# A change to a kernel

A Trainium2 kernel in Tile. Each change is traced through the code before it is run; then its result is given, and at the end why.

## The inputs

From the reference program:

~~~python
D_MODEL = 2048
BATCH = 1
SEQ = 256
DEPTH = 1
CHUNK = 64
Q_BLOCK = 128
N_MEM = 256
SB_HEADS = 8
SB_HEAD_DIM = 128
DSA_HEADS = 8
DSA_HEAD_DIM = 128
IDX_HEADS = 8
IDX_HEAD_DIM = 64
DSA_TOPK_MAX = 256
MEM_HEADS = 4
MEM_HEAD_DIM = 256
N_BRANCH = 3
SB_W = SB_HEADS * SB_HEAD_DIM
DSA_W = DSA_HEADS * DSA_HEAD_DIM
MEM_W = MEM_HEADS * MEM_HEAD_DIM
BRANCH_WIDTH = 1024
IDX_Q_W = IDX_HEADS * IDX_HEAD_DIM
GATE_W = N_BRANCH * D_MODEL
D_IN = 3 * SB_W + 3 * DSA_W + MEM_W + IDX_Q_W + IDX_HEAD_DIM + IDX_HEADS + GATE_W
D_FF = 5504
CONV_WIDTH = 3
ROPE_THETA = 10000.0
NORM_EPS = 1e-6
kernel_name = "hybrid_sb_dsa_mem_convffn_block"
_drawn_inputs = setup_inputs
def setup_inputs(seed: int = 0) -> dict:
    key = jax.random.key(seed)
    ks = jax.random.split(key, 20)
    f32 = jnp.float32
    nrm = lambda k, shape, s: jax.random.normal(k, shape, f32) * s
    gain = lambda k, shape: 1.0 + 0.02 * jax.random.normal(k, shape, f32)
    offset = jax.random.randint(ks[2], (BATCH, 1), 0, 64, dtype=jnp.int32) * CHUNK
    positions = offset + jnp.arange(SEQ, dtype=jnp.int32)[None, :]
    return {
        "x": nrm(ks[0], (BATCH, SEQ, D_MODEL), 1.0),
        "mem": nrm(ks[1], (BATCH, N_MEM, D_MODEL), 1.0),
        "positions": positions,
        "attn_norm": gain(ks[3], (DEPTH, D_MODEL)),
        "mem_norm": gain(ks[4], (DEPTH, D_MODEL)),
        "w_in": nrm(ks[5], (DEPTH, D_MODEL, D_IN), D_MODEL ** -0.5),
        "b_gate": nrm(ks[6], (DEPTH, GATE_W), 0.02),
        "dsa_q_norm": gain(ks[7], (DEPTH, DSA_HEAD_DIM)),
        "dsa_k_norm": gain(ks[8], (DEPTH, DSA_HEAD_DIM)),
        "mem_q_norm": gain(ks[9], (DEPTH, MEM_HEAD_DIM)),
        "mem_k_norm": gain(ks[10], (DEPTH, MEM_HEAD_DIM)),
        "w_mem_kv": nrm(ks[11], (DEPTH, D_MODEL, 2 * MEM_W), D_MODEL ** -0.5),
        "w_branch": nrm(ks[12], (DEPTH, N_BRANCH, BRANCH_WIDTH, D_MODEL), BRANCH_WIDTH ** -0.5),
        "w_out": nrm(ks[13], (DEPTH, D_MODEL, D_MODEL), D_MODEL ** -0.5),
        "ffn_norm": gain(ks[14], (DEPTH, D_MODEL)),
        "w_up": nrm(ks[15], (DEPTH, D_MODEL, 2 * D_FF), D_MODEL ** -0.5),
        "conv_w": nrm(ks[16], (DEPTH, CONV_WIDTH, 2 * D_FF), CONV_WIDTH ** -0.5),
        "conv_b": nrm(ks[17], (DEPTH, 2 * D_FF), 0.02),
        "w_down": nrm(ks[18], (DEPTH, D_FF, D_MODEL), D_FF ** -0.5),
    }
def setup_inputs(seed=0):
    import zlib
    import numpy as np
    out = dict(_drawn_inputs(seed))
    spreads = {}
    factors = {'attn_norm': 3.13,
     'mem_norm': 8.0,
     'b_gate': 8.0,
     'dsa_q_norm': 8.0,
     'dsa_k_norm': 8.0,
     'mem_q_norm': 8.0,
     'mem_k_norm': 8.0,
     'ffn_norm': 3.916,
     'conv_b': 4.083}
    for name, (base, spread) in spreads.items():
        noise = np.random.default_rng([zlib.crc32(name.encode()), seed]).standard_normal(out[name].shape)
        drawn = base * np.exp(spread * noise) if base else spread * noise
        out[name] = __import__('jax').numpy.asarray(drawn.astype(out[name].dtype))
    for name, factor in factors.items():
        out[name] = (out[name] * factor).astype(out[name].dtype)
    return out
~~~

## The kernel

This version passes the check below. Parts that the changes do not touch are left out, as marked.

~~~python
import math
from contextlib import ExitStack
import concourse.bass as bass
import concourse.tile as tile
from concourse import mybir
from concourse.masks import make_identity
from concourse._compat import with_exitstack
F32 = mybir.dt.float32
F32R = mybir.dt.float32r
BF16 = mybir.dt.bfloat16
I32 = mybir.dt.int32
AF = mybir.ActivationFunctionType
ALU = mybir.AluOpType
AX = mybir.AxisListType
P = 128
D = 2048
T = 256
M = 256
KD = D // P
# ... lines 20 to 26 stand in the diff
ATTN_G, MEM_G, FFN_G, B_GATE, CONV_W, CONV_B, MQ_G, MK_G, N_PRM = 0, 16, 32, 48, 96, 354, 440, 442, 444
TWO_PI = 2.0 * math.pi
C1 = 3217.0 / 512.0
C2 = round((TWO_PI - C1) * 2.0 ** 27) / 2.0 ** 27
# ... lines 31 to 41 stand in the diff
    wraw = ctx.enter_context(tc.tile_pool(name="wraw", bufs=4))
# ... lines 43 to 88 stand in the diff
    nc.scalar.dma_start(pos_i, pos)
    inv_sb = const.tile([P, 96], F32, name="inv_sb")
    nc.scalar.dma_start(inv_sb, bcast_rows(inv, 96))
    gqk_sb = const.tile([P, 2, P], F32, name="gqk_sb")
    nc.scalar.dma_start(gqk_sb, bcast_rows(gqk, 2 * P))
    ident = const.tile([P, P], F32, name="ident")
    make_identity(nc, ident)
    ident_bf = const.tile([P, P], BF16, name="ident_bf")
    nc.gpsimd.tensor_copy(ident_bf, ident)
    smask = const.tile([P, P], BF16, name="smask")
# ... lines 99 to 110 stand in the diff
    nc.vector.tensor_scalar_mul(hb, prm_sb[:, B_GATE:B_GATE + 48], 0.5)
    def rsqrt(pool, v, n):
        y = pool.tile([P, n], F32, name="rs_y")
        t = pool.tile([P, n], F32, name="rs_t")
        nc.vector.tensor_scalar(y.bitcast(I32), v.bitcast(I32), -0.5, 1597463007.0, op0=ALU.mult, op1=ALU.add)
        for _ in range(3):
            nc.vector.scalar_tensor_tensor(t, y, -0.5, v, op0=ALU.mult, op1=ALU.mult)
# ... lines 118 to 134 stand in the diff
        for tt in range(2):
            nc.tensor.transpose(pb[:, tt * P:(tt + 1) * P], r[:, tt:tt + 1].to_broadcast([P, P]), ident)
        o = pool.tile([P, T], F32, name=name)
# ... lines 138 to 164 stand in the diff
        mv = h8("mv").rearrange("p (m c) -> p m c", c=1024)
        def heads256(ps, g0, dst, b0, r=None, r2=None):
            for tt in range(2):
# ... lines 168 to 174 stand in the diff
                    nc.vector.tensor_scalar(v, ss, r2[:, tt:tt + 1], 1.0 / 256, op0=ALU.mult, op1=ALU.mult)
                    nc.vector.tensor_scalar_add(v, v, EPS)
                else:
                    nc.vector.tensor_scalar(v, ss, 1.0 / 256, EPS, op0=ALU.mult, op1=ALU.add)
                y = rsqrt(sp, v, 2)
                if r is not None:
# ... lines 181 to 187 stand in the diff
                    nc.tensor.transpose(pt[:, b * P:(b + 1) * P], nat[:, b * P:(b + 1) * P], ident)
                pv = pt.rearrange("p (h d t) -> p h d t", h=2, d=2)
# ... lines 190 to 215 stand in the diff
        def softmax_tail(e, seg, sums):
            r = sp.tile([P, 2], F32, name="rsum")
            nc.vector.reciprocal(r, sums)
            for tt, (a, b) in enumerate(seg):
                nc.vector.tensor_scalar(e[:, a:b], e[:, a:b], r[:, tt:tt + 1], None, op0=ALU.mult)
# ... lines 221 to 261 stand in the diff
        for tt in range(2):
            nc.vector.tensor_scalar(ang[:, tt * 96:(tt + 1) * 96], inv_sb, posf[:, tt:tt + 1], None, op0=ALU.mult)
        n_ = tp.tile([P, 192], F32, name="n_", bufs=1)
        nh = tp.tile([P, 192], F32, name="nh", bufs=1)
        nl = tp.tile([P, 192], F32, name="nl", bufs=1)
        nc.vector.tensor_scalar(n_, ang, 1.0 / TWO_PI, MAGIC, op0=ALU.mult, op1=ALU.add)
        nc.vector.tensor_scalar_add(n_, n_, -MAGIC)
# ... lines 269 to 271 left out
        for c_, m_ in ((C1, nh), (C1, nl), (C2, nh), (C2, nl), (C3, n_)):
            nc.vector.scalar_tensor_tensor(ang, m_, -c_, ang, op0=ALU.mult, op1=ALU.add)
        sh, ch, ab = nh, nl, n_
        nc.scalar.activation(sh, ang, AF.Sin, scale=0.5)
# ... lines 276 to 284 left out
        for i, nm in enumerate(("q", "k")):
            tb = tp.tile([P, 2, 4, 64], F32, name="tab_" + nm, bufs=1)
            for tt in range(2):
                g1, g2 = gqk_sb[:, i, 0:64], gqk_sb[:, i, 64:128]
                nc.vector.tensor_mul(tb[:, tt, 0, :], g1, cs[:, tt, 0:64])
                nc.vector.tensor_mul(tb[:, tt, 1, :], g2, sn[:, tt, 0:64])
                nc.vector.tensor_mul(tb[:, tt, 2, :], g2, cs[:, tt, 0:64])
# ... lines 292 to 298 stand in the diff
            def v(i):
                return tmp[:, i, :w].rearrange("p (h d) -> p h d", d=half)
            x1, x2 = src[:, :, 0:half], src[:, :, half:2 * half]
            nc.vector.tensor_mul(v(0), x1, b(c1))
            nc.vector.tensor_mul(v(1), x2, b(s2))
            nc.vector.tensor_mul(v(2), x2, b(c2))
# ... lines 305 to 332 stand in the diff
            nc.scalar.activation(kz[:, :, tt * P:(tt + 1) * P], pt[:, :256].rearrange("p (z t) -> p z t", t=P), AF.Copy)
        dq = h8("dqT").rearrange("p (h t) -> p h t", t=T)
        dk = h8("dkT").rearrange("p (h t) -> p h t", t=T)
# ... lines 336 to 347 stand in the diff
                    y = rsqrt(sp, v, 4)
# ... lines 349 to 355 stand in the diff
                    for h in range(4):
                        nc.tensor.transpose(pt[:, h * P:(h + 1) * P], nat[:, h * P:(h + 1) * P], ident)
# ... lines 358 to 366 stand in the diff
            sc = tp.tile([P, T], F32, name="sc", bufs=1)
            per = 512 // nk
            for g in range(8 // per):
                pl = pa.tile([P, 512], F32, name="s", bufs=2)
                for j in range(per):
                    h = g * per + j
                    mm(pl[:, j * nk:(j + 1) * nk], qiT[:, h // 2, tt * P:(tt + 1) * P], kz[:, h % 2, :nk], True, True)
# ... lines 374 to 385 left out
            for r in range(TOPK // 8):
                m8 = sp.tile([P, 8], F32, name="m8")
                nc.vector.max(out=m8, in_=cur[:, :nk])
                nxt = tp.tile([P, T], F32, name="cur")
                nc.vector.match_replace(out=nxt[:, :nk], in_to_replace=m8, in_values=cur[:, :nk], imm_value=-3.4e38)
                cur = nxt
# ... lines 392 to 398 stand in the diff
            mm(pS[:, 0:128], dq[:, h, 0:P], dk[:, h, 0:P], True, True)
            mm(pS[:, 128:384], dq[:, h, P:T], dk[:, h, :], True, True)
            e = tp.tile([P, 512], F32, name="e")[:, :384]
            nc.vector.scalar_tensor_tensor(e, pS[:, :384], P ** -0.5, sel, op0=ALU.mult, op1=ALU.add)
            mx = sp.tile([P, 2], F32, name="mx")
            for tt, (a, b) in enumerate(seg):
                nc.vector.reduce_max(mx[:, tt:tt + 1], e[:, a:b], axis=AX.X)
            nc.vector.tensor_scalar_mul(mx, mx, -1.0)
            sums = sp.tile([P, 2], F32, name="sums")
            for tt, (a, b) in enumerate(seg):
                nc.scalar.activation(e[:, a:b], e[:, a:b], AF.Exp, bias=mx[:, tt:tt + 1],
                                     accum_out=sums[:, tt:tt + 1])
            softmax_tail(e, seg, sums)
            pt = pa.tile([P, 512], F32, name="t")
            nc.tensor.transpose(pt[:, 0:128], e[:, 0:128], ident)
            nc.tensor.transpose(pt[:, 128:256], e[:, 128:256], ident)
            nc.tensor.transpose(pt[:, 256:384], e[:, 256:384], ident)
            pT = tp.tile([P, 512], F32, name="pT")
# ... lines 417 to 436 stand in the diff
            mm(pz[:, 256:384], sk[:, h, P:T], sq[:, h, P:T], False, False)
            mm(pz[:, 0:128], ident_bf, smask, False, False)
            mm(pz[:, 256:384], ident_bf, smask, False, True)
            az = tp.tile([P, 512], F32, name="e")[:, :384]
            nc.scalar.activation(az, pz[:, :384], AF.Abs)
            nc.scalar.activation(az, az, AF.Exp, scale=-1.0)
            nc.scalar.activation(az, az, AF.Ln, bias=1.0)
            nc.vector.scalar_tensor_tensor(az, pz[:, :384], 0.0, az, op0=ALU.max, op1=ALU.add)
            ah = tp.tile([P, 384], F32R, name="ah")
            al = tp.tile([P, 384], F32R, name="al")
            nc.scalar.activation(ah, az, AF.Copy)
            nc.vector.tensor_sub(al, az, ah.bitcast(F32))
            for i, a_ in enumerate((ah, al)):
                mm(pz[:, 0:256], tri[:, 0, :], a_[:, 0:256], False, False)
                mm(pz[:, 128:256], tri[:, 1, :], a_[:, 256:384], False, False)
                mm(pz[:, 256:384], tri[:, 0, :], a_[:, 256:384], False, i == 1)
            pT = tp.tile([P, 512], F32, name="pT")
# ... lines 454 to 501 stand in the diff
                x2.append(xr)
            for q in range(2):
                pt = pa.tile([P, 2, T], F32, name="t")
                for k in range(2):
                    for tt in range(2):
                        nc.tensor.transpose(pt[:, k, tt * P:(tt + 1) * P],
# ... lines 508 to 516 stand in the diff
        r2 = rsqrt(const, v, 2)
        r2b = bcast_cols(const, r2, "r2b")
# ... lines 519 to 539 stand in the diff
                                         bias=col(CONV_B + blk))
                    nc.vector.scalar_tensor_tensor(cv[:, b, :], u[:, b, 1:T + 1], col(CONV_W + 86 + blk), cv[:, b, :],
                                                   op0=ALU.mult, op1=ALU.add)
                    nc.vector.scalar_tensor_tensor(cv[:, b, :], u[:, b, 0:T], col(CONV_W + blk), cv[:, b, :],
                                                   op0=ALU.mult, op1=ALU.add)
                conv.append(cv)
# ... lines 546 to 564 stand in the diff
    import concourse.bacc as bacc
    from concourse.bass_utils import run_bass_kernel_spmd
    c = np.ascontiguousarray
    x, mem, positions = np.asarray(x)[0], np.asarray(mem)[0], np.asarray(positions)[0]
# ... lines 569 to 583 stand in the diff
            for n in _ORDER]
    out = nc.dram_tensor("out_0", (T, D), F32, kind="ExternalOutput").ap()
    with tile.TileContext(nc) as tc:
        hybrid_block(tc, *args, out)
    r = run_bass_kernel_spmd(nc, [{f"in_{n}": a for n, a in arrays.items()}], core_ids=[0])
    return r.results[0]["out_0"].reshape(1, T, D)
~~~

## The check

Each version is built for the chip and then run in the instruction-level simulator with its race detector on. The run must end, and the outputs must be finite and agree with the reference within bounds. A version can fail by a data race, a semaphore race, a deadlock, NaN or inf, wrong values, a read of memory that it has not written, or a refusal by the build. The simulator fills memory that was never written with NaN and refuses most reads of bytes that still belong to an earlier tile. Tile gives a tile its slot at its first write; tiles of one tag take their slots in the order in which the code first writes them, while other ready work may be reordered; a deadlock over slots is found when the kernel is built.

## Change 1, to the kernel above

~~~diff
--- before.py
+++ after.py
@@ -20,7 +20,6 @@
 DFF = 5504
 NFF = DFF // P
 EPS = 1e-6
-KT = 2
 TOPK = 64
 CHUNK = 64
 QA, KA, VA, QB, KB, VB, QM, QI, GL = 0, 1024, 2048, 3072, 4096, 5120, 6144, 7168, 7752
@@ -31,11 +30,36 @@
 C3 = TWO_PI - C1 - C2
 MAGIC = 12582912.0
 NEG = -1.0e30
+def weight_chunks():
+    for c in range(4):
+        yield "kv", KD, c * 512, 512
+    for base, n in ((QM, 1024), (QI, 512), (QI + 512, 72), (KB, 1024), (QB, 1024), (VB, 1024)):
+        for c in range(0, n, 512):
+            yield "in", KD, base + c, min(512, n - c)
+    for br in (2, 1, 0):
+        for c in range(0, D, 256):
+            yield "in", KD, GL + br * D + c, 256
+            yield "b%d" % br, D // 2 // P, c, 256
+        if br == 2:
+            for base, n in ((KA, 256), (QA, 256), (VA, 512)):
+                for c in range(0, 1024, n):
+                    yield "in", KD, base + c, n
+    for c in range(4):
+        yield "out", KD, c * 512, 512
+    for c in range(0, DFF, 256):
+        for half in range(2):
+            yield "up", KD, half * DFF + c, min(256, DFF - c)
+    for c in range(4):
+        yield "down", NFF, c * 512, 512
+def weight_tiles():
+    for name, nk, c0, n in weight_chunks():
+        kt = min(8, 1024 // n)
+        for j in range(0, nk, kt):
+            yield name, j, min(kt, nk - j), c0, n
 def bcast_rows(ap, n):
     return bass.AP(tensor=ap.tensor, offset=ap.offset, ap=[[0, P], [1, n]])
 @with_exitstack
-def hybrid_block(ctx: ExitStack, tc: tile.TileContext, x, xT, mem, memT, pos, inv, prm, gqk,
-                 w_in, w_mem_kv, w_branch, w_out, w_up, w_down, out):
+def hybrid_block(ctx: ExitStack, tc: tile.TileContext, x, xT, mem, memT, pos, inv, prm, gqk, wts, out):
     nc = tc.nc
     PSUM = bass.MemoryType.PSUM
     const = ctx.enter_context(tc.tile_pool(name="const", bufs=1))
@@ -43,46 +67,51 @@
     whl = ctx.enter_context(tc.tile_pool(name="whl", bufs=3))
     xp = ctx.enter_context(tc.tile_pool(name="xp", bufs=1))
     dram = ctx.enter_context(tc.tile_pool(name="dram", bufs=1, space=bass.MemoryType.DRAM))
-    pj = ctx.enter_context(tc.tile_pool(name="pj", bufs=4, space=PSUM))
+    pj = ctx.enter_context(tc.tile_pool(name="pj", bufs=2, space=PSUM))
     pa = ctx.enter_context(tc.tile_pool(name="pa", bufs=1, space=PSUM))
     def mm(o, l, r, start, stop):
         nc.tensor.matmul(o, l, r, start=start, stop=stop, skip_group_check=True)
-    def raw_tile():
-        return wraw.tile([P, KT, 512], F32, name="raw")
-    def w_tiles(w, nk, c0, n):
-        for j in range(0, nk, KT):
-            kn = min(KT, nk - j)
-            raw = raw_tile()
-            nc.sync.dma_start(raw[:, :kn, :n],
-                              w[j * P:(j + kn) * P, c0:c0 + n].rearrange("(k p) c -> p k c", p=P))
-            hi = whl.tile([P, KT, 512], F32R, name="whi")
-            lo = whl.tile([P, KT, 512], F32R, name="wlo")
+    tiles = enumerate(weight_tiles())
+    def w_tiles(name, nk, c0, n):
+        j = 0
+        while j < nk:
+            at, (name_, j_, kn, c0_, n_) = next(tiles)
+            assert (name_, j_, c0_, n_) == (name, j, c0, n), (name, j, c0, n)
+            raw = wraw.tile([P, 1024], F32, name="raw")
+            nc.sync.dma_start(raw[:, :kn * n], wts[at, :, :kn * n])
+            hi = whl.tile([P, 1024], F32R, name="whi")
+            lo = whl.tile([P, 1024], F32R, name="wlo")
             with tc.high_priority():
-                nc.scalar.activation(hi[:, :kn, :n], raw[:, :kn, :n], AF.Copy)
-                nc.vector.tensor_sub(lo[:, :kn, :n], raw[:, :kn, :n], hi[:, :kn, :n].bitcast(F32))
+                nc.scalar.activation(hi[:, :kn * n], raw[:, :kn * n], AF.Copy)
+                nc.vector.tensor_sub(lo[:, :kn * n], raw[:, :kn * n], hi[:, :kn * n].bitcast(F32))
             for k in range(kn):
-                yield j + k, hi[:, k, :n], lo[:, k, :n]
-    def proj_rows(ah, al, w, nk, c0, n):
-        ps = [pj.tile([P, 512], F32, name="pj") for _ in range(2)]
-        for kt, hi, lo in w_tiles(w, nk, c0, n):
+                yield j + k, hi[:, k * n:(k + 1) * n], lo[:, k * n:(k + 1) * n]
+            j += kn
+    def proj_rows(a, name, nk, c0, n):
+        ps = pj.tile([P, 2, 512], F32, name="pj")
+        for kt, hi, lo in w_tiles(name, nk, c0, n):
             for tt in range(2):
-                lh = ah(kt)[:, tt * P:(tt + 1) * P]
-                ll = al(kt)[:, tt * P:(tt + 1) * P]
-                mm(ps[tt][:, :n], lh, hi, kt == 0, False)
-                mm(ps[tt][:, :n], lh, lo, False, False)
-                mm(ps[tt][:, :n], ll, hi, False, kt == nk - 1)
+                d = ps[:, tt, :n]
+                lh, ll = (a[:, kt, i, tt * P:(tt + 1) * P] for i in range(2))
+                mm(d, lh, hi, kt == 0, False)
+                mm(d, lh, lo, False, False)
+                mm(d, ll, hi, False, kt == nk - 1)
         return ps
-    def proj_cols(ah, al, w, nk, c0, n):
-        nb = n // P
-        ps = [pj.tile([P, 2, T], F32, name="pj") for _ in range((nb + 1) // 2)]
-        for kt, hi, lo in w_tiles(w, nk, c0, n):
-            for b in range(nb):
-                d = ps[b // 2][:, b % 2, :]
+    def proj_cols(a, name, nk, c0, n):
+        ps = pj.tile([P, 2, 2, T], F32, name="pj")
+        for kt, hi, lo in w_tiles(name, nk, c0, n):
+            for b in range(n // P):
                 wh, wl = hi[:, b * P:(b + 1) * P], lo[:, b * P:(b + 1) * P]
-                mm(d, wh, ah(kt), kt == 0 and b % 2 == 0, False)
-                mm(d, wh, al(kt), False, False)
-                mm(d, wl, ah(kt), False, kt == nk - 1)
+                mm(ps[:, b], wh, a[:, kt], kt == 0, False)
+                mm(ps[:, b, 0, :], wl, a[:, kt, 0, :], False, kt == nk - 1)
         return ps
+    def split(dst, src, scale=1.0):
+        nc.scalar.activation(dst[..., 0, :], src, AF.Copy, scale=scale)
+        if isinstance(scale, float) and scale == 1.0:
+            nc.vector.tensor_sub(dst[..., 1, :], src, dst[..., 0, :].bitcast(F32))
+        else:
+            nc.vector.scalar_tensor_tensor(dst[..., 1, :], src, scale, dst[..., 0, :].bitcast(F32),
+                                           op0=ALU.mult, op1=ALU.subtract)
     prm_sb = const.tile([P, N_PRM], F32, name="prm_sb")
     nc.scalar.dma_start(prm_sb, prm)
     pos_i = const.tile([P, 2], I32, name="pos_i")
@@ -99,12 +128,6 @@
     nc.gpsimd.memset(smask, 0.0)
     nc.gpsimd.affine_select(out=smask, in_=smask, compare_op=ALU.is_gt, fill=NEG, base=0,
                             pattern=[[1, P]], channel_multiplier=-1)
-    tri_f = const.tile([P, 2, P], F32, name="tri_f")
-    nc.gpsimd.memset(tri_f, -1.0)
-    nc.gpsimd.affine_select(out=tri_f[:, 0, :], in_=tri_f[:, 0, :], compare_op=ALU.is_ge, fill=0.0, base=0,
-                            pattern=[[-1, P]], channel_multiplier=1)
-    tri = const.tile([P, 2, P], F32R, name="tri")
-    nc.vector.tensor_copy(tri, tri_f)
     def col(i):
         return prm_sb[:, i:i + 1]
     hb = const.tile([P, 48], F32, name="hb")
@@ -118,17 +141,14 @@
             nc.vector.tensor_mul(t, t, y)
             nc.vector.scalar_tensor_tensor(y, t, 1.5, y, op0=ALU.add, op1=ALU.mult)
         return y
-    def row_rstd(pool, src):
-        ss = pool.tile([P, 2, 2], F32, name="ss")
+    def row_rstd(pool, rows, src):
+        ss = pool.tile([P, 2], F32, name="ss")
         for tt in range(2):
-            for h in range(2):
-                nat = raw_tile().rearrange("p k c -> p (k c)")
-                nc.sync.dma_start(nat, src[tt * P:(tt + 1) * P, h * 1024:(h + 1) * 1024])
-                junk = pool.tile([P, 1024], BF16, name="junk")
-                nc.scalar.activation(junk, nat, AF.Square, accum_out=ss[:, tt, h:h + 1])
+            nat = rows.tile([P, D], F32, name="nat_rows", tag="h8")
+            nc.scalar.dma_start(nat, src[tt * P:(tt + 1) * P, :])
+            nc.scalar.activation(nat, nat, AF.Square, accum_out=ss[:, tt:tt + 1])
         v = pool.tile([P, 2], F32, name="msq")
-        nc.vector.tensor_add(v, ss[:, :, 0], ss[:, :, 1])
-        nc.vector.tensor_scalar(v, v, 1.0 / D, EPS, op0=ALU.mult, op1=ALU.add)
+        nc.vector.tensor_scalar(v, ss, 1.0 / D, EPS, op0=ALU.mult, op1=ALU.add)
         return rsqrt(pool, v, 2)
     def bcast_cols(pool, r, name):
         pb = pa.tile([P, 512], F32, name="t")
@@ -138,27 +158,31 @@
         nc.vector.tensor_copy(o, pb[:, :T])
         return o
     x2d = dram.tile([T, D], F32, name="x2d")
-    xh = xp.tile([P, KD, T], F32R, name="xh")
-    xl = xp.tile([P, KD, T], F32R, name="xl")
+    xc = xp.tile([P, KD, 2, T], F32R, name="xc")
     with ExitStack() as actx:
-        hp = actx.enter_context(tc.tile_pool(name="hp", bufs=8))
+        hp = actx.enter_context(tc.tile_pool(name="hp", bufs=6))
+        op = actx.enter_context(tc.tile_pool(name="op", bufs=2))
         sp = actx.enter_context(tc.tile_pool(name="sp", bufs=2))
         t5 = actx.enter_context(tc.tile_pool(name="t5", bufs=2))
+        tg = actx.enter_context(tc.tile_pool(name="tg", bufs=2))
+        tri_f = t5.tile([P, 512], F32, name="nat")[:, :256].rearrange("p (a b) -> p a b", b=P)
+        nc.gpsimd.memset(tri_f, -1.0)
+        nc.gpsimd.affine_select(out=tri_f[:, 0, :], in_=tri_f[:, 0, :], compare_op=ALU.is_ge, fill=0.0, base=0,
+                                pattern=[[-1, P]], channel_multiplier=1)
+        tri = const.tile([P, 2, P], F32R, name="tri")
+        nc.vector.tensor_copy(tri, tri_f)
         def h8(name):
             return hp.tile([P, 2048], F32, name=name, tag="h8")
         mctx = ExitStack()
         yp = mctx.enter_context(tc.tile_pool(name="yp", bufs=1))
-        mh = yp.tile([P, KD, M], F32R, name="mh")
-        ml = yp.tile([P, KD, M], F32R, name="ml")
-        for q in range(4):
-            piece = raw_tile().rearrange("p a b -> p (a b)").rearrange("p (k t) -> p k t", t=M)
-            nc.sync.dma_start(piece, memT[4 * q * P:4 * (q + 1) * P, :].rearrange("(k p) t -> p k t", p=P))
-            for k in range(4):
-                kt = 4 * q + k
-                nc.scalar.activation(mh[:, kt, :], piece[:, k, :], AF.Copy, scale=col(MEM_G + kt))
-                nc.vector.scalar_tensor_tensor(ml[:, kt, :], piece[:, k, :], col(MEM_G + kt),
-                                               mh[:, kt, :].bitcast(F32), op0=ALU.mult, op1=ALU.subtract)
-        rmem = row_rstd(yp, mem)
+        mc = yp.tile([P, KD, 2, M], F32R, name="mc")
+        mf = op.tile([P, KD, M], F32, name="mf", tag="oc")
+        pieces = ((0, 1), (1, 4), (4, 8), (8, 12), (12, 16))
+        for a, b in pieces:
+            nc.scalar.dma_start(mf[:, a:b, :], memT[a * P:b * P, :].rearrange("(k p) t -> p k t", p=P))
+        for kt in range(KD):
+            split(mc[:, kt], mf[:, kt, :], col(MEM_G + kt))
+        rmem = row_rstd(yp, hp, mem)
         rmem2 = yp.tile([P, 2], F32, name="rmem2")
         nc.vector.tensor_mul(rmem2, rmem, rmem)
         mkT = h8("mkT").rearrange("p (b t) -> p b t", t=M)
@@ -168,7 +192,7 @@
                 ss = sp.tile([P, 2], F32, name="ss2")
                 junk = t5.tile([P, 512], BF16, name="junk5")
                 for h in range(2):
-                    nc.scalar.activation(junk[:, h * 256:(h + 1) * 256], ps[tt][:, h * 256:(h + 1) * 256], AF.Square,
+                    nc.scalar.activation(junk[:, h * 256:(h + 1) * 256], ps[:, tt, h * 256:(h + 1) * 256], AF.Square,
                                          accum_out=ss[:, h:h + 1])
                 v = sp.tile([P, 2], F32, name="v2")
                 if r is not None:
@@ -181,7 +205,7 @@
                     nc.vector.tensor_scalar(y, y, r[:, tt:tt + 1], None, op0=ALU.mult)
                 nat = t5.tile([P, 512], F32, name="nat")
                 for h in range(2):
-                    nc.vector.tensor_scalar(nat[:, h * 256:(h + 1) * 256], ps[tt][:, h * 256:(h + 1) * 256],
+                    nc.vector.tensor_scalar(nat[:, h * 256:(h + 1) * 256], ps[:, tt, h * 256:(h + 1) * 256],
                                             y[:, h:h + 1], None, op0=ALU.mult)
                 pt = pa.tile([P, 512], F32, name="t")
                 for b in range(4):
@@ -190,26 +214,27 @@
                 for d in range(2):
                     nc.scalar.activation(dst[:, b0 + d:b0 + 4:2, tt * P:(tt + 1) * P], pv[:, :, d, :], AF.Copy,
                                          scale=col(g0 + d))
-        mhf, mlf = (lambda kt: mh[:, kt, :]), (lambda kt: ml[:, kt, :])
+        def normalize_x():
+            rx = row_rstd(yp, hp, x)
+            rxb = bcast_cols(yp, rx, "rxb")
+            xf = op.tile([P, KD, T], F32, name="xf", tag="oc")
+            for a, b in pieces[2:]:
+                a = 0 if a == 4 else a
+                nc.scalar.dma_start(xf[:, a:b, :], xT[a * P:b * P, :].rearrange("(k p) t -> p k t", p=P))
+            for kt in range(KD):
+                nc.vector.scalar_tensor_tensor(xf[:, kt, :], xf[:, kt, :], col(ATTN_G + kt), rxb,
+                                               op0=ALU.mult, op1=ALU.mult)
+            for q in range(4):
+                split(xc[:, 4 * q:4 * q + 4], xf[:, 4 * q:4 * q + 4, :])
         for c in range(2):
-            ps = proj_rows(mhf, mlf, w_mem_kv, KD, c * 512, 512)
+            ps = proj_rows(mc, "kv", KD, c * 512, 512)
+            if c == 0:
+                normalize_x()
             heads256(ps, MK_G, mkT, 4 * c, rmem, rmem2)
         for c in range(2):
-            ps = proj_rows(mhf, mlf, w_mem_kv, KD, 1024 + c * 512, 512)
+            ps = proj_rows(mc, "kv", KD, 1024 + c * 512, 512)
             for mt in range(2):
-                nc.scalar.activation(mv[:, mt, c * 512:(c + 1) * 512], ps[mt], AF.Copy, scale=rmem[:, mt:mt + 1])
-        rx = row_rstd(yp, x)
-        rxb = bcast_cols(yp, rx, "rxb")
-        for q in range(4):
-            piece = raw_tile().rearrange("p a b -> p (a b)").rearrange("p (k t) -> p k t", t=T)
-            nc.sync.dma_start(piece, xT[4 * q * P:4 * (q + 1) * P, :].rearrange("(k p) t -> p k t", p=P))
-            for k in range(4):
-                nc.vector.scalar_tensor_tensor(piece[:, k, :], piece[:, k, :], col(ATTN_G + 4 * q + k), rxb,
-                                               op0=ALU.mult, op1=ALU.mult)
-            s = slice(4 * q, 4 * q + 4)
-            nc.scalar.activation(xh[:, s, :], piece, AF.Copy)
-            nc.vector.tensor_sub(xl[:, s, :], piece, xh[:, s, :].bitcast(F32))
-        xhf, xlf = (lambda kt: xh[:, kt, :]), (lambda kt: xl[:, kt, :])
+                nc.scalar.activation(mv[:, mt, c * 512:(c + 1) * 512], ps[:, mt], AF.Copy, scale=rmem[:, mt:mt + 1])
         mctx.close()
         tctx = ExitStack()
         tp = tctx.enter_context(tc.tile_pool(name="tp", bufs=2))
@@ -221,41 +246,6 @@
         def weighted_values(o, pt, v_of):
             mm(o, v_of(0), pt[:, 0:T], True, False)
             mm(o[:, P:T], v_of(1), pt[:, T:T + P], False, True)
-        mqT = h8("mqT").rearrange("p (b t) -> p b t", t=T)
-        for c in range(2):
-            ps = proj_rows(xhf, xlf, w_in, KD, QM + c * 512, 512)
-            heads256(ps, MQ_G, mqT, 4 * c)
-        om = h8("om").rearrange("p (b t) -> p b t", t=T)
-        seg = ((0, 256), (256, 512))
-        scl = 256 ** -0.5
-        for h in range(4):
-            pS = pa.tile([P, 512], F32, name="s", bufs=2)
-            for tt, (a, b) in enumerate(seg):
-                for d in range(2):
-                    mm(pS[:, a:b], mqT[:, 2 * h + d, tt * P:(tt + 1) * P], mkT[:, 2 * h + d, :],
-                       tt == 0 and d == 0, d == 1)
-            mx = sp.tile([P, 2], F32, name="mx")
-            nc.vector.reduce_max(mx, pS.rearrange("p (a b) -> p a b", b=256), axis=AX.X)
-            nc.vector.tensor_scalar_mul(mx, mx, -scl)
-            e = tp.tile([P, 512], F32, name="e")
-            sums = sp.tile([P, 2], F32, name="sums")
-            for tt, (a, b) in enumerate(seg):
-                nc.scalar.activation(e[:, a:b], pS[:, a:b], AF.Exp, bias=mx[:, tt:tt + 1], scale=scl,
-                                     accum_out=sums[:, tt:tt + 1])
-            softmax_tail(e, seg, sums)
-            pt = pa.tile([P, 512], F32, name="t")
-            for mt in range(2):
-                for tt in range(2):
-                    nc.tensor.transpose(pt[:, mt * 256 + tt * P:mt * 256 + (tt + 1) * P],
-                                        e[:, tt * 256 + mt * P:tt * 256 + (mt + 1) * P], ident)
-            pT = tp.tile([P, 512], F32, name="pT")
-            nc.scalar.activation(pT, pt, AF.Copy)
-            for d in range(2):
-                po = pa.tile([P, T], F32, name="o")
-                for mt in range(2):
-                    mm(po, mv[:, mt, h * 256 + d * P:h * 256 + (d + 1) * P], pT[:, mt * 256:(mt + 1) * 256],
-                       mt == 0, mt == 1)
-                nc.vector.tensor_copy(om[:, 2 * h + d, :], po)
         posf = sp.tile([P, 2], F32, name="posf")
         nc.vector.tensor_copy(posf, pos_i)
         ang = tp.tile([P, 192], F32, name="ang", bufs=1)
@@ -292,7 +282,7 @@
                 nc.vector.tensor_mul(tb[:, tt, 3, :], g1, sn[:, tt, 0:64])
             tabs[nm] = tb
         def rope(dst, src, c1, s2, c2, s1, nh_, half):
-            tmp = tp.tile([P, 4, 256], F32, name="rt")
+            tmp = tp.tile([P, 4, 256], F32, name="rt", bufs=1)
             w = nh_ * half
             def b(t):
                 return t.unsqueeze(1).to_broadcast([P, nh_, half])
@@ -305,28 +295,88 @@
             nc.vector.tensor_mul(v(3), x1, b(s1))
             nc.vector.tensor_sub(dst[:, :, 0:half], v(0), v(1))
             nc.vector.tensor_add(dst[:, :, half:2 * half], v(2), v(3))
+        mqT = h8("mqT").rearrange("p (b t) -> p b t", t=T)
+        for c in range(2):
+            ps = proj_rows(xc, "in", KD, QM + c * 512, 512)
+            heads256(ps, MQ_G, mqT, 4 * c)
+        om = op.tile([P, 8, 2, T], F32R, name="om", tag="oc")
+        seg = ((0, 256), (256, 512))
+        scl = 256 ** -0.5
+        for h in range(4):
+            pS = pa.tile([P, 512], F32, name="s", bufs=2)
+            for tt, (a, b) in enumerate(seg):
+                for d in range(2):
+                    mm(pS[:, a:b], mqT[:, 2 * h + d, tt * P:(tt + 1) * P], mkT[:, 2 * h + d, :],
+                       tt == 0 and d == 0, d == 1)
+            mx = sp.tile([P, 2], F32, name="mx")
+            nc.vector.reduce_max(mx, pS.rearrange("p (a b) -> p a b", b=256), axis=AX.X)
+            nc.vector.tensor_scalar_mul(mx, mx, -scl)
+            e = tp.tile([P, 512], F32, name="e")
+            sums = sp.tile([P, 2], F32, name="sums")
+            for tt, (a, b) in enumerate(seg):
+                nc.scalar.activation(e[:, a:b], pS[:, a:b], AF.Exp, bias=mx[:, tt:tt + 1], scale=scl,
+                                     accum_out=sums[:, tt:tt + 1])
+            softmax_tail(e, seg, sums)
+            pt = pa.tile([P, 512], F32, name="t")
+            for mt in range(2):
+                for tt in range(2):
+                    nc.tensor.transpose(pt[:, mt * 256 + tt * P:mt * 256 + (tt + 1) * P],
+                                        e[:, tt * 256 + mt * P:tt * 256 + (mt + 1) * P], ident)
+            pT = tp.tile([P, 512], F32, name="pT")
+            nc.scalar.activation(pT, pt, AF.Copy)
+            for d in range(2):
+                po = pa.tile([P, T], F32, name="o")
+                for mt in range(2):
+                    mm(po, mv[:, mt, h * 256 + d * P:h * 256 + (d + 1) * P], pT[:, mt * 256:(mt + 1) * 256],
+                       mt == 0, mt == 1)
+                split(om[:, 2 * h + d], po)
+        acc = []
+        def merge(br, o, then=None):
+            first = not acc
+            if first:
+                acc.extend(h8("acc").rearrange("p (b t) -> p b t", t=T) for _ in range(2))
+            for c in range(8):
+                pg = proj_cols(xc, "in", KD, GL + br * D + c * 256, 256)
+                th = tg.tile([P, 2, T], F32, name="th")
+                nc.scalar.activation(th, pg[:, :, 1, :], AF.Copy)
+                nc.vector.tensor_add(th, pg[:, :, 0, :], th)
+                for b in range(2):
+                    i = br * 16 + c * 2 + b
+                    nc.scalar.activation(th[:, b, :], th[:, b, :], AF.Tanh, scale=0.5, bias=hb[:, i:i + 1])
+                pb = proj_cols(o, "b%d" % br, 8, c * 256, 256)
+                a_ = acc[c // 4][:, (c % 4) * 2:(c % 4) * 2 + 2, :]
+                t_ = tg.tile([P, 2, T], F32, name="pbr", bufs=2)
+                nc.scalar.activation(t_, pb[:, :, 1, :], AF.Copy)
+                nc.vector.tensor_add(t_, pb[:, :, 0, :], t_)
+                if first:
+                    nc.vector.scalar_tensor_tensor(a_, th, 1.0, t_, op0=ALU.add, op1=ALU.mult)
+                    continue
+                nc.vector.scalar_tensor_tensor(t_, th, 1.0, t_, op0=ALU.add, op1=ALU.mult)
+                nc.vector.tensor_add(a_, a_, t_)
+                if then is not None:
+                    then(slice(2 * c, 2 * c + 2), a_)
         qiT = hp.tile([P, 2048], F32, name="qiT", tag="h8").rearrange("p (b t) -> p b t", t=512)[:, :, :T]
         kz = tp.tile([P, 2, T], F32, name="kz", bufs=1)
         wsc = tp.tile([P, 2, 8], F32, name="wsc", bufs=1)
-        ps = proj_rows(xhf, xlf, w_in, KD, QI, 512)
+        ps = proj_rows(xc, "in", KD, QI, 512)
         for tt in range(2):
             c_, s_ = cs[:, tt, 64:96], sn[:, tt, 64:96]
             nat = t5.tile([P, 512], F32, name="nat")
-            rope(nat.rearrange("p (h d) -> p h d", d=64), ps[tt].rearrange("p (h d) -> p h d", d=64),
+            rope(nat.rearrange("p (h d) -> p h d", d=64), ps[:, tt].rearrange("p (h d) -> p h d", d=64),
                  c_, s_, c_, s_, 8, 32)
             pt = pa.tile([P, 512], F32, name="t")
             for b in range(4):
                 nc.tensor.transpose(pt[:, b * P:(b + 1) * P], nat[:, b * P:(b + 1) * P], ident)
             nc.scalar.activation(qiT[:, :, tt * P:(tt + 1) * P], pt.rearrange("p (b t) -> p b t", t=P), AF.Copy)
-        ps = proj_rows(xhf, xlf, w_in, KD, QI + 512, 72)
+        ps = proj_rows(xc, "in", KD, QI + 512, 72)
         for tt in range(2):
             c_, s_ = cs[:, tt, 64:96], sn[:, tt, 64:96]
             nat = t5.tile([P, 512], F32, name="nat")
             kn = nat[:, :256].rearrange("p (z d) -> p z d", d=P)
             nc.vector.memset(nat[:, :256], 0.0)
-            rope(kn[:, 0:1, 0:64], ps[tt][:, 0:64].unsqueeze(1), c_, s_, c_, s_, 1, 32)
+            rope(kn[:, 0:1, 0:64], ps[:, tt, 0:64].unsqueeze(1), c_, s_, c_, s_, 1, 32)
             nc.vector.tensor_copy(kn[:, 1, 64:128], kn[:, 0, 0:64])
-            nc.vector.tensor_scalar_mul(wsc[:, tt, :], ps[tt][:, 64:72], 8.0 ** -0.5 * 64.0 ** -0.5)
+            nc.vector.tensor_scalar_mul(wsc[:, tt, :], ps[:, tt, 64:72], 8.0 ** -0.5 * 64.0 ** -0.5)
             pt = pa.tile([P, 512], F32, name="t")
             for z in range(2):
                 nc.tensor.transpose(pt[:, z * P:(z + 1) * P], kn[:, z, :], ident)
@@ -336,12 +386,12 @@
         dv = h8("dv").rearrange("p (m c) -> p m c", c=1024)
         for nm, base, dst in (("k", KB, dk), ("q", QB, dq)):
             for c in range(2):
-                ps = proj_rows(xhf, xlf, w_in, KD, base + c * 512, 512)
+                ps = proj_rows(xc, "in", KD, base + c * 512, 512)
                 for tt in range(2):
                     ss = sp.tile([P, 4], F32, name="ss4")
                     junk = t5.tile([P, 512], BF16, name="junk5")
                     for h in range(4):
-                        nc.scalar.activation(junk[:, h * P:(h + 1) * P], ps[tt][:, h * P:(h + 1) * P], AF.Square,
+                        nc.scalar.activation(junk[:, h * P:(h + 1) * P], ps[:, tt, h * P:(h + 1) * P], AF.Square,
                                              accum_out=ss[:, h:h + 1])
                     v = sp.tile([P, 4], F32, name="v4")
                     nc.vector.tensor_scalar(v, ss, 1.0 / P, EPS, op0=ALU.mult, op1=ALU.add)
@@ -349,7 +399,7 @@
                     nat = t5.tile([P, 512], F32, name="nat")
                     nv = nat.rearrange("p (h d) -> p h d", d=P)
                     tb = tabs[nm]
-                    rope(nv, ps[tt].rearrange("p (h d) -> p h d", d=P),
+                    rope(nv, ps[:, tt].rearrange("p (h d) -> p h d", d=P),
                          tb[:, tt, 0, :], tb[:, tt, 1, :], tb[:, tt, 2, :], tb[:, tt, 3, :], 4, 64)
                     nc.vector.tensor_mul(nv, nv, y.unsqueeze(2).to_broadcast([P, 4, P]))
                     pt = pa.tile([P, 512], F32, name="t")
@@ -358,9 +408,9 @@
                     nc.scalar.activation(dst[:, 4 * c:4 * c + 4, tt * P:(tt + 1) * P],
                                          pt.rearrange("p (h t) -> p h t", t=P), AF.Copy)
         for c in range(2):
-            ps = proj_rows(xhf, xlf, w_in, KD, VB + c * 512, 512)
+            ps = proj_rows(xc, "in", KD, VB + c * 512, 512)
             for mt in range(2):
-                nc.scalar.activation(dv[:, mt, c * 512:(c + 1) * 512], ps[mt], AF.Copy)
+                nc.scalar.activation(dv[:, mt, c * 512:(c + 1) * 512], ps[:, mt], AF.Copy)
         sel = tp.tile([P, 384], F32, name="sel", bufs=1)
         for tt in range(2):
             nk = P * (tt + 1)
@@ -392,7 +442,7 @@
             s_ = sel[:, 0:128] if tt == 0 else sel[:, 128:384]
             nc.vector.tensor_tensor(s_, cur[:, :nk], sc[:, :nk], op=ALU.is_equal)
             nc.vector.tensor_scalar_mul(s_, s_, NEG)
-        od = h8("od").rearrange("p (h t) -> p h t", t=T)
+        od = op.tile([P, 8, 2, T], F32R, name="od", tag="oc")
         seg = ((0, 128), (128, 384))
         for h in range(8):
             pS = pa.tile([P, 512], F32, name="s", bufs=2)
@@ -417,20 +467,22 @@
             nc.scalar.activation(pT[:, :384], pt[:, :384], AF.Copy)
             po = pa.tile([P, T], F32, name="o")
             weighted_values(po, pT, lambda s: dv[:, s, h * P:(h + 1) * P])
-            nc.vector.tensor_copy(od[:, h, :], po)
+            split(od[:, h], po)
+        merge(2, om)
         sq = h8("sqT").rearrange("p (h t) -> p h t", t=T)
         sk = h8("skT").rearrange("p (h t) -> p h t", t=T)
         sv = h8("sv").rearrange("p (m c) -> p m c", c=1024)
         for base, dst, scl in ((KA, sk, 1.0), (QA, sq, P ** -0.5)):
-            for c in range(2):
-                ps = proj_cols(xhf, xlf, w_in, KD, base + c * 512, 512)
-                for b in range(2):
-                    nc.scalar.activation(dst[:, 4 * c + 2 * b:4 * c + 2 * b + 2, :], ps[b], AF.Copy, scale=scl)
+            for c in range(4):
+                ps = proj_cols(xc, "in", KD, base + c * 256, 256)
+                d = dst[:, 2 * c:2 * c + 2, :]
+                nc.scalar.activation(d, ps[:, :, 1, :], AF.Copy, scale=scl)
+                nc.vector.scalar_tensor_tensor(d, ps[:, :, 0, :], scl, d, op0=ALU.mult, op1=ALU.add)
         for c in range(2):
-            ps = proj_rows(xhf, xlf, w_in, KD, VA + c * 512, 512)
+            ps = proj_rows(xc, "in", KD, VA + c * 512, 512)
             for mt in range(2):
-                nc.scalar.activation(sv[:, mt, c * 512:(c + 1) * 512], ps[mt], AF.Copy)
-        osb = h8("osb").rearrange("p (h t) -> p h t", t=T)
+                nc.scalar.activation(sv[:, mt, c * 512:(c + 1) * 512], ps[:, mt], AF.Copy)
+        osb = op.tile([P, 8, 2, T], F32R, name="osb", tag="oc")
         for h in range(8):
             pz = pa.tile([P, 512], F32, name="s", bufs=2)
             mm(pz[:, 0:256], sk[:, h, 0:P], sq[:, h, :], True, False)
@@ -454,48 +506,21 @@
             nc.scalar.activation(pT[:, :384], pz[:, :384], AF.Exp)
             po = pa.tile([P, T], F32, name="o")
             weighted_values(po, pT, lambda s: sv[:, s, h * P:(h + 1) * P])
-            nc.vector.tensor_copy(osb[:, h, :], po)
-        acc = [h8("acc").rearrange("p (b t) -> p b t", t=T) for _ in range(2)]
+            split(osb[:, h], po)
+        merge(1, od)
         tctx.close()
         gp = actx.enter_context(tc.tile_pool(name="gp", bufs=1))
-        tp = actx.enter_context(tc.tile_pool(name="tg", bufs=2))
-        gh = gp.tile([P, KD, T], F32R, name="gh")
-        gl = gp.tile([P, KD, T], F32R, name="gl")
-        for i, (br, o) in enumerate(((2, om), (1, od), (0, osb))):
-            oh = hp.tile([P, 8, T], F32R, name="oh", tag="h8")
-            ol = hp.tile([P, 8, T], F32R, name="ol", tag="h8")
-            nc.scalar.activation(oh, o, AF.Copy)
-            nc.vector.tensor_sub(ol, o, oh.bitcast(F32))
-            for c in range(4):
-                pg = proj_cols(xhf, xlf, w_in, KD, GL + br * D + c * 512, 512)
-                th = tp.tile([P, 4, T], F32, name="th")
-                for b in range(4):
-                    nc.scalar.activation(th[:, b, :], pg[b // 2][:, b % 2, :], AF.Tanh, scale=0.5,
-                                         bias=hb[:, br * 16 + c * 4 + b:br * 16 + c * 4 + b + 1])
-                pb = proj_cols(lambda kt: oh[:, kt, :], lambda kt: ol[:, kt, :], w_branch[br], 8, c * 512, 512)
-                for q in range(2):
-                    a_ = acc[c // 2][:, (c % 2) * 4 + 2 * q:(c % 2) * 4 + 2 * q + 2, :]
-                    t_ = th[:, 2 * q:2 * q + 2, :]
-                    if i == 0:
-                        nc.vector.scalar_tensor_tensor(a_, t_, 1.0, pb[q], op0=ALU.add, op1=ALU.mult)
-                        continue
-                    nc.vector.scalar_tensor_tensor(t_, t_, 1.0, pb[q], op0=ALU.add, op1=ALU.mult)
-                    nc.vector.tensor_add(a_, a_, t_)
-                    if i == 2:
-                        s = slice(4 * c + 2 * q, 4 * c + 2 * q + 2)
-                        nc.scalar.activation(gh[:, s, :], a_, AF.Copy, scale=0.5)
-                        nc.vector.scalar_tensor_tensor(gl[:, s, :], a_, 0.5, gh[:, s, :].bitcast(F32),
-                                                       op0=ALU.mult, op1=ALU.subtract)
-        x2h = xp.tile([P, KD, T], F32R, name="x2h", tag="xh")
-        x2l = xp.tile([P, KD, T], F32R, name="x2l", tag="xl")
+        mg = gp.tile([P, KD, 2, T], F32R, name="mg")
+        merge(0, osb, lambda blocks, a_: split(mg[:, blocks], a_, 0.5))
+        x2c = xp.tile([P, KD, 2, T], F32R, name="x2c", tag="xc")
         ss = const.tile([P, 2, 4], F32, name="ssx2")
         for c in range(4):
-            ps = proj_rows(lambda kt: gh[:, kt, :], lambda kt: gl[:, kt, :], w_out, KD, c * 512, 512)
+            ps = proj_rows(mg, "out", KD, c * 512, 512)
             x2 = []
             for tt in range(2):
-                xr = tp.tile([P, 512], F32, name="xr", bufs=4)
+                xr = tg.tile([P, 512], F32, name="xr", tag=("th", "pbr")[tt])
                 nc.sync.dma_start(xr, x[tt * P:(tt + 1) * P, c * 512:(c + 1) * 512])
-                nc.vector.tensor_add(xr, xr, ps[tt])
+                nc.vector.tensor_add(xr, xr, ps[:, tt])
                 nc.sync.dma_start(x2d[tt * P:(tt + 1) * P, c * 512:(c + 1) * 512], xr)
                 junk = t5.tile([P, 512], BF16, name="junk5")
                 nc.scalar.activation(junk, xr, AF.Square, accum_out=ss[:, tt, c:c + 1])
@@ -508,9 +533,7 @@
                                             x2[tt][:, (2 * q + k) * P:(2 * q + k + 1) * P], ident)
                 for k in range(2):
                     kt = 4 * c + 2 * q + k
-                    nc.scalar.activation(x2h[:, kt, :], pt[:, k, :], AF.Copy, scale=col(FFN_G + kt))
-                    nc.vector.scalar_tensor_tensor(x2l[:, kt, :], pt[:, k, :], col(FFN_G + kt),
-                                                   x2h[:, kt, :].bitcast(F32), op0=ALU.mult, op1=ALU.subtract)
+                    split(x2c[:, kt], pt[:, k, :], col(FFN_G + kt))
         v = const.tile([P, 2], F32, name="vx2")
         nc.vector.reduce_sum(v, ss, axis=AX.X)
         nc.vector.tensor_scalar(v, v, 1.0 / D, EPS, op0=ALU.mult, op1=ALU.add)
@@ -519,21 +542,19 @@
     with ExitStack() as fctx:
         ap_ = fctx.enter_context(tc.tile_pool(name="ap", bufs=1))
         up = fctx.enter_context(tc.tile_pool(name="up", bufs=2))
-        fh = ap_.tile([P, NFF, T], F32R, name="fh")
-        fl = ap_.tile([P, NFF, T], F32R, name="fl")
-        x2hf, x2lf = (lambda kt: x2h[:, kt, :]), (lambda kt: x2l[:, kt, :])
-        for c0 in range(0, NFF, 4):
-            nb = min(4, NFF - c0)
+        fc = ap_.tile([P, NFF, 2, T], F32R, name="fc")
+        for c0 in range(0, NFF, 2):
+            nb = min(2, NFF - c0)
             conv = []
             for half in range(2):
-                ps = proj_cols(x2hf, x2lf, w_up, KD, half * DFF + c0 * P, nb * P)
-                u = up.tile([P, 4, T + 2], F32, name="u")
+                ps = proj_cols(x2c, "up", KD, half * DFF + c0 * P, nb * P)
+                u = up.tile([P, 2, T + 2], F32, name="u", bufs=3)
                 nc.gpsimd.memset(u[:, :, 0:2], 0.0)
-                for q in range((nb + 1) // 2):
-                    n = min(2, nb - 2 * q)
-                    nc.vector.tensor_mul(u[:, 2 * q:2 * q + n, 2:], ps[q][:, :n, :],
-                                         r2b.unsqueeze(1).to_broadcast([P, n, T]))
-                cv = up.tile([P, 4, T], F32, name="cv%d" % half)
+                uv = u[:, :nb, 2:]
+                nc.scalar.activation(uv, ps[:, :nb, 1, :], AF.Copy)
+                nc.vector.tensor_add(uv, ps[:, :nb, 0, :], uv)
+                nc.vector.tensor_mul(uv, uv, r2b.unsqueeze(1).to_broadcast([P, nb, T]))
+                cv = up.tile([P, 2, T], F32, name="cv%d" % half)
                 for b in range(nb):
                     blk = half * NFF + c0 + b
                     nc.scalar.activation(cv[:, b, :], u[:, b, 2:], AF.Identity, scale=col(CONV_W + 172 + blk),
@@ -546,19 +567,15 @@
             g_, v_ = conv[0][:, :nb, :], conv[1][:, :nb, :]
             nc.scalar.activation(g_, g_, AF.Silu)
             nc.vector.tensor_mul(v_, g_, v_)
-            s = slice(c0, c0 + nb)
-            nc.scalar.activation(fh[:, s, :], v_, AF.Copy)
-            nc.vector.tensor_sub(fl[:, s, :], v_, fh[:, s, :].bitcast(F32))
+            split(fc[:, c0:c0 + nb], v_)
         for c in range(4):
-            ps = proj_rows(lambda kt: fh[:, kt, :], lambda kt: fl[:, kt, :], w_down, NFF, c * 512, 512)
+            ps = proj_rows(fc, "down", NFF, c * 512, 512)
             for tt in range(2):
                 xr = up.tile([P, 512], F32, name="xr2")
                 nc.sync.dma_start(xr, x2d[tt * P:(tt + 1) * P, c * 512:(c + 1) * 512])
-                o = up.tile([P, 512], F32, name="o")
-                nc.vector.tensor_add(o, xr, ps[tt])
-                nc.sync.dma_start(out[tt * P:(tt + 1) * P, c * 512:(c + 1) * 512], o)
-_ORDER = ["x", "xT", "mem", "memT", "pos", "inv", "prm", "gqk", "w_in", "w_mem_kv", "w_branch", "w_out", "w_up",
-          "w_down"]
+                nc.vector.tensor_add(xr, xr, ps[:, tt])
+                nc.sync.dma_start(out[tt * P:(tt + 1) * P, c * 512:(c + 1) * 512], xr)
+_ORDER = ["x", "xT", "mem", "memT", "pos", "inv", "prm", "gqk", "wts"]
 def kernel(x, mem, positions, attn_norm, mem_norm, w_in, b_gate, dsa_q_norm, dsa_k_norm, mem_q_norm, mem_k_norm,
            w_mem_kv, w_branch, w_out, ffn_norm, w_up, conv_w, conv_b, w_down):
     import numpy as np
@@ -569,15 +586,22 @@
     rows = [attn_norm, mem_norm, ffn_norm, b_gate, conv_w, conv_b, mem_q_norm, mem_k_norm]
     prm = np.concatenate([np.asarray(a).reshape(-1, P) for a in rows], axis=0)
     half = lambda n: (10000.0 ** (-np.arange(n) / n)).astype(np.float32)
+    w_branch = np.asarray(w_branch)[0]
+    mats = {"in": np.asarray(w_in)[0], "kv": np.asarray(w_mem_kv)[0], "out": np.asarray(w_out)[0],
+            "up": np.asarray(w_up)[0], "down": np.asarray(w_down)[0], "b0": w_branch[0], "b1": w_branch[1],
+            "b2": w_branch[2]}
+    plan = list(weight_tiles())
+    wts = np.zeros((len(plan), P, 1024), mats["in"].dtype)
+    for at, (name, j, kn, c0, n) in enumerate(plan):
+        block = mats[name][j * P:(j + kn) * P, c0:c0 + n].reshape(kn, P, n)
+        wts[at, :, :kn * n] = block.transpose(1, 0, 2).reshape(P, kn * n)
     arrays = {
         "x": c(x), "xT": c(x.T), "mem": c(mem), "memT": c(mem.T),
         "pos": c(positions.reshape(2, P).T),
         "inv": c(np.concatenate([half(64), half(32)]).reshape(1, 96)),
         "prm": c(prm.T),
         "gqk": c(np.concatenate([np.asarray(dsa_q_norm), np.asarray(dsa_k_norm)], axis=0).reshape(1, 2 * P)),
-        "w_in": c(np.asarray(w_in)[0]), "w_mem_kv": c(np.asarray(w_mem_kv)[0]),
-        "w_branch": c(np.asarray(w_branch)[0]), "w_out": c(np.asarray(w_out)[0]),
-        "w_up": c(np.asarray(w_up)[0]), "w_down": c(np.asarray(w_down)[0]),
+        "wts": wts,
     }
     nc = bacc.Bacc("TRN2", target_bir_lowering=False, num_devices=1)
     args = [nc.dram_tensor(f"in_{n}", arrays[n].shape, mybir.dt.from_np(arrays[n].dtype), kind="ExternalInput").ap()
~~~

### Trace

1. The hunks, in diff order.
 - Constants and generators: `KT` goes; `weight_chunks` and `weight_tiles` fix a weight order.
 - Pools and projections: `pj` goes to 2 bufs of `[P, 2, 512]`; `w_tiles` reads `wts[at]`; `proj_rows` and `proj_cols` take a combined hi/lo operand; `split` is new.
 - `tri_f` moves into a `t5` "nat" tile.
 - `row_rstd` uses whole rows in tag "h8".
 - `xh`/`xl` become `xc`; `hp` goes from 8 to 6; `op` (tag "oc", 2 bufs) is new, and `tg` is opened earlier.
 - `mc` and `mf` replace `mh`/`ml`. `normalize_x` holds the x norm and is called after the first kv projection.
 - The memory attention moves after the rope code. `merge` replaces the branch loop and runs three times.
 - `x2c`, `fc` and `u` get new shapes. The host packs `wts`.

2. Weight order. Does each consumer ask for what the generator yields?
 - kv 0, 512, 1024, 1536 match the two `c` loops.
 - QM, QI, QI+512 (72 wide), then KB, QB, VB match the code.
 - `merge(2, om)` takes "in" then "b2" per 256 columns, then come KA and QA at 256 and VA at 512, then `merge(1)`, `merge(0)`, out, up, down. All match.
 - kn: n=512 gives 2, n=256 gives 4, n=72 gives 8 (576 columns), and the last "up" chunk, n=128, gives 8 (1024 columns). "down" with nk=43 ends at j=42 with kn=1. The host writes `[:kn * n]` in the same k-major layout that `hi[:, k * n:(k + 1) * n]` reads. The order holds.

3. PSUM. `pj` tiles are 4 KiB, two banks each; two bufs take four banks. `pa` has "t" 1, "s" 2 and "o" 1, four banks. The total is 8.
 - In `proj_cols`, `ps[:, b]` is 2·256 fp32, exactly one bank, so the start at `kt == 0` clears only its own bank. Moving `a[:, kt]` is 512 columns, within the limit.
 - `wl` is added into half 0 only, so half 0 plus half 1 gives wh·ah + wl·ah + wh·al. Consumers copy half 1 to SBUF and then add half 0, which leaves one PSUM input per vector instruction. The Trainium skill's PSUM page allows at most one such input, so this is legal.

4. `split`. With scale 1.0 it computes src − hi; otherwise src·scale − hi. In `split(om[:, 2 * h + d], po)` the only PSUM input is `po`. In `split(mg[:, blocks], a_, 0.5)` both inputs are in SBUF. The arithmetic is right.

5. SBUF space, the phase with `yp` open, in bytes.
 - const about 6624; wraw 16384; whl 24576; xc 32768; hp 49152; op 32768. Sum 162272.
 - sp about 768; t5 6144; tg 8192. Sum 177376.
 - mc 32768, rxb 1024, small tiles about 160. Sum about 211328, against about 208 KiB.
 It appears to fit, by about 1.5 KiB; a few small tiles stand in left-out lines.

6. "oc" with 2 slots: mf, xf, om, od, osb. om is first written after mf's reads, od after xf's, osb after `merge(2, om)` has read om. At most two live at once.
 "h8" with 6 slots: four nat_rows, mkT, mv, mqT, then qiT, dk, dq, dv (after the memory attention), acc twice, sk, sq, sv. Live counts stay within 6.

7. `yp` has bufs=1, and `row_rstd(yp, ...)` is called twice. Which tile is `rmem`? `return rsqrt(pool, v, 2)` returns `y = pool.tile([P, n], F32, name="rs_y")`, so `rmem` is itself the single "rs_y" slot of `yp`. `normalize_x` runs `rx = row_rstd(yp, hp, x)`, which first writes a second "rs_y" in `yp`. That write needs `rmem` released.
 The readers of `rmem` in code order: `rmem2`; then `heads256(ps, MK_G, mkT, 4 * c, rmem, rmem2)` for c=0 and c=1; then `scale=rmem[:, mt:mt + 1]` for c=0 and c=1. Before the change, the x norm stood after all of them. Now it stands ahead of both `heads256` calls.
 A release depends on all accessors, so `rx` waits for the last `mv` activation. Alone that is only a delay. Does anything that activation needs depend on `rx`?

8. Follow `rx` forward. `rxb = bcast_cols(yp, rx, "rxb")` first writes `pb`, tag "t" of `pa`, one slot, by transposes that read `rx`. In code order this `pb` comes before every "t" tile of `heads256`. First writes of a tag keep code order, so the `pt` of c=0 cannot be written until `pb` is, and `pb` waits for `rx`.

9. How far can the kv part run without `pt`?
 - c=0: `ps` in pj slot 0. For tt=0 and tt=1, `nat` takes both "nat" slots (`tri_f` is already consumed by `tensor_copy(tri, tri_f)`). Both nats wait for `nc.tensor.transpose(pt[...], nat[...], ident)`, which needs `pt`. All reads of slot 0 finish.
 - c=1: `ps` in pj slot 1. `y` for tt=0 and tt=1 can be computed, using the two `sp` slots, so these reads of `rmem` can finish. The `nat` of c=1, tt=0 needs a slot held by c=0, whose transposes are blocked. So `ps[:, tt, ...]` of c=1 is never fully read, and pj slot 1 stays held.
 - First value chunk: pj slot 0 is free, and its `mv` activations run.
 - Second value chunk: its `ps` needs pj slot 1, still held. Its `mv` activations, the last readers of `rmem`, cannot run.

10. The ring: last `mv` activation → pj slot 1 → c=1 `nat` writes → "nat" slots → c=0 transposes into `pt` → "t" after `pb` → `rx` → "rs_y" in `yp` → release of `rmem` → last `mv` activation. Could another order avoid it? "rs_y" has one slot, "t" one, "nat" two, pj two, and each tag's first writes are fixed in code order. `rmem` stays live regardless. The cycle exists on every schedule.

11. Remaining places.
 - `xr` takes tags "th" and "pbr", 2 KiB each and one per tt, so its two live tiles sit in separate tags.
 - `mg` in `gp` opens after `tctx.close()` and needs 32768, about what `mc` needed.
 - `x2c` reuses "xc" after its last reader in `merge(0)`.
 - `u` columns 0:2 are memset and 2: are written for `:nb`; reads stay within nb.

12. Weighing. Weight order, banks, flags and arithmetic hold by the printed lines. The space total is tight but seems to fit, a lesser risk of refusal. The certain fault is the slot cycle of step 10, which the forecast expects the build to find while allocating slots, before any value is computed.

Verdict before the run: it deadlocks (chance of passing: 5 in 100).

### Result

The version deadlocked.

~~~text
DeadlockException: Deadlock detected!
Tile rs_y_340 (needed by I-342, InstTensorScalarPtr from kernel.py::138) is waiting for a slot of tag 'rs_y' (without tag= or offset=, a tile's tag is its name) of pool 'yp' (bufs=1); all of that tag's slots are held by rs_y_170.
Tile nat_610 (needed by I-611, InstTensorScalarPtr from kernel.py::208) is waiting for a slot of tag 'nat' (without tag= or offset=, a tile's tag is its name) of pool 't5' (bufs=2); all of that tag's slots are held by nat_405, nat_435.
Tile pj_797 (needed by I-804, InstMatmult from kernel.py::73) is waiting for a slot of tag 'pj' (without tag= or offset=, a tile's tag is its name) of pool 'pj' (bufs=2); all of that tag's slots are held by pj_445, pj_650.
Tile whi_854 (needed by I-856, InstActivation from kernel.py::85) is waiting for a slot of tag 'whi' (without tag= or offset=, a tile's tag is its name) of pool 'whl' (bufs=3); all of that tag's slots are held by whi_800, whi_818, whi_836.
Tile raw_924 (needed by I-925, InstDMACopy from kernel.py::81) is waiting for a slot of tag 'raw' (without tag= or offset=, a tile's tag is its name) of pool 'wraw' (bufs=4); all of that tag's slots are held by raw_852, raw_870, raw_888, raw_906.
If the tiles on a line above must be live at the same time, raise bufs= for their tag or give some of them another tag.
  line 610, in kernel: with tile.TileContext(nc) as tc:
~~~

## Trying a fix

Steps 7 to 10 found this ring: `rs_y_340` is `rx`, the holder `rs_y_170` is `rmem`, and `nat_610` and `pj_797` are its "nat" and `pj` links. A repair must let `rmem` outlive its "rs_y" slot; a separate `yp` tile adds nothing to `tp`'s phase.

~~~diff
--- before.py
+++ after.py
@@ -183,5 +183,6 @@
         for kt in range(KD):
             split(mc[:, kt], mf[:, kt, :], col(MEM_G + kt))
-        rmem = row_rstd(yp, hp, mem)
+        rmem = yp.tile([P, 2], F32, name="rmem")
+        nc.vector.tensor_copy(rmem, row_rstd(yp, hp, mem))
         rmem2 = yp.tile([P, 2], F32, name="rmem2")
         nc.vector.tensor_mul(rmem2, rmem, rmem)
~~~

The copy is the last reader of the first "rs_y" tile, so `rx` gets its slot, `pb` completes, and the "t", "nat" and `pj` tiles flow again. The values stay the same. The new tile adds about 32 bytes in `yp`, where about 1.5 KiB seemed free. The larger risk is space: `tp` has about 35,500 bytes, its printed tiles take about 32320, and left-out tiles must fit in the rest. A pass is more likely. Chance of passing: 77 in 100.

The patched version passed the check.

The run confirms that the deadlock is gone and the space suffices; the patched version was not run on a chip. The patch cures the fault and keeps the early `normalize_x()`. `rx` still waits for the copy, a small order. Two statements need correcting: "A repair must let `rmem` outlive" its slot, though another slot for `rx` would also do, and "Steps 7 to 10 found this ring", though its `pj` link is wrong and its "nat" wait, which is real, is not needed to close the ring.

## Why change 1 failed

The rule: `yp` has bufs=1, a slot frees after the last access to its tile, and a tag's first writes keep code order. `rsqrt` returns the slot's own tile, so a second call in the same bufs=1 pool waits for every reader of the first result.

In the passing kernel the second call, `row_rstd(yp, x)`, stood after the last `mv` activation, so no reader of `rmem` depended on it. Once it moved ahead, the last of those readers, the `mv` activations, did depend on it, through two tags. `pb` comes before the `pt` tiles of `heads256` in "t", and `mkT` comes before `mv` in "h8". The first value chunk's activations, themselves readers of `rmem`, are the first writes of `mv`, so they cannot run while `pt` is blocked, even with their projection finished.

On a chip. The build stops while the instructions are being ordered, so no program exists and nothing reaches a chip.

The trace in hindsight. The forecast was right. Step 7 decided it, by seeing that `rmem` is the returned "rs_y" tile; step 8 found the link from `rx` to the blocked `pt`.

Step 9 is wrong about the value chunks. It says: "First value chunk: pj slot 0 is free, and its `mv` activations run". The message shows both pj slots held, by pj_445 and pj_650, so those activations had not run: `mkT` and `mv` share tag "h8", and `mkT` is first written from the blocked `pt`, before `mv`. The next statement, that the second value chunk "needs pj slot 1, still held", and the link from the last `mv` activation to pj slot 1 in step 10 do not hold either: pj_797 waits for any slot of its tag, so had the first chunk's activations run, it could have taken pj slot 0. The ring closes through "h8" instead: `mv` activations → first write of `mkT` → `pt` → `pb` → `rx` → release of `rmem` → `mv` activations.

Step 5 admits small tiles in left-out lines; the patched version passed, so its space doubt is settled.

To carry over. When a helper that returns a tile from a bufs=1 pool is called a second time, or its second call is moved earlier, list every later reader of the first returned tile and check that none depends on the second call, also through another tag's first-write order.
